# A change to a kernel

A Trainium2 kernel in raw Bass. Each change is traced through the code before it is run; then its result is given, and at the end why.

## The inputs

From the reference program:

~~~python
D_MODEL = 1024
BATCH = 1
SEQ = 256
DEPTH = 2
GRID_W = 64
CTX_LEN = 256
D_FF = 2816
MIX_W = D_MODEL
A_W = MIX_W // 2
B_W = MIX_W - A_W
GMLP_GROUPS = 4
GMLP_CH = A_W // GMLP_GROUPS
GMLP_CHUNK = 128
HGRN_HEADS = 4
HGRN_K = B_W // HGRN_HEADS
HGRN_V = B_W // HGRN_HEADS
HGRN_CHUNK = 64
IN_W = 2 * A_W + 5 * B_W
N_MOD = 9
EPS = 1e-6
POS_THETA = 10000.0
_first_inputs = first_inputs
_narrow_inputs = first_inputs
DEPTH_2 = 1
N_MEM = 256
HEAD_DIM = 64
DIL_PATTERNS = ((128, 1), (512, 4), (2048, 16))
N_GROUPS = len(DIL_PATTERNS)
ATTN_SLOTS = 4
ATTN_HEADS = N_GROUPS * ATTN_SLOTS
ATTN_WIDTH = ATTN_HEADS * HEAD_DIM
ATTN_OUT = ATTN_SLOTS * HEAD_DIM
ROT_DIM = HEAD_DIM // 4
ROPE_THETA = 500000.0
CONV_WIDTH = 768
CONV_K = 3
MEM_HEADS = 4
MEM_HEAD_DIM = 128
MEM_WIDTH = MEM_HEADS * MEM_HEAD_DIM
N_BRANCH = 3
IN_SIZES = (ATTN_WIDTH, ATTN_WIDTH, ATTN_WIDTH, CONV_WIDTH, CONV_WIDTH, CONV_WIDTH,
            MEM_WIDTH, N_BRANCH * D_MODEL)
TOP_K = 2
def setup_inputs(seed=0):
    out = dict(first_inputs(seed))
    for name, value in second_inputs(seed + 1).items():
        if name != "x":
            out[name + "_2"] = value
    return out
def setup_inputs(seed=0):
    import zlib
    import numpy as np
    out = dict(_drawn_inputs(seed))
    spreads = {}
    factors = {'g_mix_2': 3.105,
     'g_mem_2': 8.0,
     'g_qn_attn_2': 8.0,
     'g_kn_attn_2': 8.0,
     'g_qn_mem_2': 8.0,
     'g_kn_mem_2': 8.0,
     'g_ffn_2': 2.985,
     'b_router_group_2': 17.182,
     'b_router_expert_2': 24.445}
    for name, (base, spread) in spreads.items():
        noise = np.random.default_rng([zlib.crc32(name.encode()), seed]).standard_normal(out[name].shape)
        drawn = base * np.exp(spread * noise) if base else spread * noise
        out[name] = __import__('jax').numpy.asarray(drawn.astype(out[name].dtype))
    for name, factor in factors.items():
        out[name] = (out[name] * factor).astype(out[name].dtype)
    return out
~~~

## The kernel

This version passes the check below. Parts that the changes do not touch are left out, as marked.

~~~python
from contextlib import ExitStack, contextmanager
import numpy as np
import concourse.bass as bass
from concourse import mybir
F32 = mybir.dt.float32
I32 = mybir.dt.int32
ALU = mybir.AluOpType
ACT = mybir.ActivationFunctionType
AX = mybir.AxisListType.X
P = 128
D = 1024
KD = D // P
L = 256
# ... lines 14 to 17 left out
N_MOD = 9
# ... lines 19 to 21 left out
SLAB = KD * 256
# ... lines 23 to 32 left out
WORK = 24064
# ... lines 34 to 40 left out
QUAD = P // CAP
N_QUAD = N_EXP // QUAD
# ... lines 43 to 52 stand in the diff
    if stage[0] == "z" and stage[3] in HALVED_Z.get(stage[1:3], ()):
        return ("z", *stage[1:3])
    if stage[0] == "down" and stage[1:4] in HALVED_DOWN:
        return ("down", *stage[1:4])
    return None
# ... lines 58 to 60 left out
    return stage[3] in (0, 1, 2, 3, 6, 7)
# ... lines 62 to 90 left out
        before = {}
# ... lines 92 to 101 left out
def gate_up(run, pairs):
    return [(kind, *run, p) for p in pairs for kind in ("gate", "up")]
def down(run, pairs):
    out = []
    for p in pairs:
        out += [("down", *run, p, i) for i in range(len(DOWN_K))]
        out.append(("square", run[1], p, "h"))
    return out
# ... lines 110 to 117 left out
    return stage[0] in ("ada", "gate", "up", "down", "z", "wo", "mem", "in2", "proj", "out2")
def spread_out(main, side, gaps=None):
    total = sum(map(is_slab, main))
    gaps = total if gaps is None else gaps
    out, seen, done = [], 0, 0
    for stage in main:
        out.append(stage)
        if is_slab(stage):
            seen += 1
            upto = min(seen * len(side) // gaps, len(side))
            for bundle in side[done:upto]:
                out += bundle
            done = upto
    assert done == len(side)
    return out
def ada(l, first, last):
# ... lines 134 to 138 left out
def vector_ada(l, first, last):
    out = [[("vada", l, i, c)] for i in range(4 * first, 4 * last) for c in range(2)] + [[] for _ in range(5)]
    for i in range(first, last):
        end = 8 * (i - first) + 7
# ... lines 143 to 148 stand in the diff
        out += [[], [("score", l, s, hh, 0)], [("score", l, s, hh, 1), ("value", l, s, hh, 0)]]
        last = [("value", l, s, hh, 1)] + ([("inter", l, s, hh)] if l == 0 else []) + [("head", l, s, hh)]
# ... lines 151 to 157 left out
    for stage in plan:
# ... lines 159 to 166 left out
def with_halves(plan):
    before = [[] for _ in plan]
    slabs = [n for n, stage in enumerate(plan) if is_slab(stage)]
    runs = dict.fromkeys(run_of(plan[n]) for n in slabs if is_halved(plan[n]))
    for run in runs:
        mine = [i for i, n in enumerate(slabs) if run_of(plan[n]) == run]
        at = slabs[mine[0] - 4]
        if run[0] != "down":
            norm = ("norm", *run[1:], 1) if run[0] == "z" else ("norm", *run[:2], 2 * run[2])
            ready = max(n for n in range(slabs[mine[0]]) if plan[n] == norm)
            read = [n for n in range(slabs[mine[0]]) if plan[n][0] == "gmlp"]
            at = max([at, ready + 1] + ([read[-1] + 1] if run[0] == 0 and read else []))
            before[at].append(("halves", norm[2], run))
        for n, i in enumerate(mine):
            lead = 2 if n < 2 or mine[n - 2] < i - 2 else 1
            before[max(slabs[i - lead], at)].append(("combine", *plan[slabs[i]]))
    return [one for more, stage in zip(before, plan) for one in (*more, stage)]
def places(slabs):
    lent = set()
    for run in dict.fromkeys(run_of(stage) for stage in slabs if is_halved(stage)):
        mine = [k for k, stage in enumerate(slabs) if run_of(stage) == run]
        lent |= set(range(mine[0] - 3, mine[-1] + 1))
    last, used = [None] * RING, [0] * RING
# ... lines 190 to 197 left out
        last[i] = k
        if k in lent and k + 1 not in lent:
            last[LENT] = k
    name = {i: AHEAD + n for n, i in enumerate(sorted(range(RING), key=lambda i: last[i]))}
    return [(name[i], after, n) for i, after, n in rows], lender, name[LENT], {name[i]: last[i] for i in range(RING)}
def first_order():
    plan = [("ada", 0, i) for i in range(2)] + [("warm", 3), ("ada", 0, 2), ("warm", 3), ("ada", 0, 3), ("warm", 3), ("ada", 0, 4), ("turn", 0, 0), ("warm", 2)] + [("square", 1, p, "h") for p in range(4)]
# ... lines 205 to 222 stand in the diff
    z = fresh_z(0, 0, range(14))
    plan += z[:2] + [("sum", 1, "uv"), ("norm", 0, 1, 2)] + z[2:6] + [("gates", 0, 0, 0)] + z[6:10]
# ... lines 225 to 238 stand in the diff
    main = gate_up(run, range(11)) + down(run, range(4))
    plan += main[:1] + [("turn", 1, 5)] + main[1:2] + more[5:6] + main[2:3] + more[6:7] + main[3:4] + more[7:] + main[4:5]
    plan += [("turn", 1, 6)] + main[5:]
    run = (1, 1, 0)
# ... lines 243 to 246 left out
    side = [[("decay", 1, 0, 0)]] + heads(1, 0)
    plan += spread_out(gate_up(run, range(2, 11)) + down(run, range(4)), side)
    v0, v1, u0, u1, og0, og1 = fresh_z(1, 0, (4, 5, 10, 11, 12, 13))
    mem = [("mem", j) for j in range(4)]
# ... lines 251 to 259 left out
    run = (1, 0, 1)
# ... lines 261 to 266 left out
def second_order():
    slabs = [("in2", "qk", j) for j in range(6)] + [("in2", "qm", j) for j in range(2)] + [("in2", "va", j) for j in range(3)]
# ... lines 269 to 271 left out
    side = [[] for _ in slabs]
    for i in range(10):
        at = i if i < 6 else i + 1
# ... lines 275 to 284 left out
    plan = []
    for slab, more in zip(slabs, side):
# ... lines 287 to 293 left out
class Counts:
    def __init__(self, plan):
        self.slab, self.group, self.freed, self.h_norms, self.norm_at, self.residual = {}, {}, {}, {}, {}, {}
# ... lines 297 to 303 stand in the diff
        self.place, self.lender, self.lent, self.last_in = places([stage for stage in plan if is_slab(stage)])
        for n, stage in enumerate(plan):
            kind = stage[0]
# ... lines 307 to 313 stand in the diff
                groups += 1
            if is_halved(stage):
                if n in self.group:
                    assert groups < 4 or self.freed[groups - 4], (n, stage)
# ... lines 318 to 424 left out
            elif kind == "wo":
                self.d += 1
                self.freed[self.group[n]] = ("d", self.d)
                added[stage[2], stage[3]] = self.d
            elif kind == "ada":
# ... lines 430 to 445 stand in the diff
                self.sq_at[n] = squares
# ... lines 447 to 455 left out
def build(nc, a, out):
    with ExitStack() as ctx:
# ... lines 458 to 467 left out
        ones = sb("ones", [P, P])
# ... lines 469 to 471 left out
        pmt = sb("pmt", [P, 2 * 8 * P])
# ... lines 473 to 481 left out
        work = sb("work", [P, WORK])
        ps = ctx.enter_context(nc.psum_tensor("ps", [P, 8, 512], F32))
        psf = ps[:].rearrange("p b n -> p (b n)")
        off = [0]
        def shaped(v, *shape):
            names = "abcd"[:len(shape)]
            return v if len(shape) == 1 else v.rearrange(
                f"p ({' '.join(names)}) -> p {' '.join(names)}", **dict(zip(names, shape)))
# ... lines 490 to 508 left out
        states = shaped(sreg[:], 8, P)
        opart = shaped(sreg[:], 4, L)
        posi = sreg[:, 0:L].bitcast(I32)
        pm = shaped(pmt[:, 0:8 * P], 8, P)
# ... lines 513 to 519 stand in the diff
        part_sums = part(2, 5, P)
        lf_at = off[0]
# ... lines 522 to 526 left out
        uv_at = off[0]
        uu = part(4, L)
        vg = part(2, 512)
        uv = shaped(work[:, uv_at:uv_at + KD * L], KD, L)
        ex_at = off[0]
        ex = part(2, LEVELS + 2, L)
# ... lines 533 to 541 stand in the diff
        oa = part(2, L)
        om = part(4, L)
# ... lines 544 to 593 left out
        ev_d = sem("ev_d")
        turned = sem("turned")
        mod_done = sem("mod_done")
        a_full = [sem(f"a_full{i}") for i in range(len(ada_w))]
        a_free = sem("a_free")
        acc_sum = sem("acc_sum")
# ... lines 600 to 602 left out
        xsum = sem("xsum")
# ... lines 604 to 623 left out
        msum = sem("msum")
# ... lines 625 to 630 left out
        h_done = sem("h_done")
# ... lines 632 to 644 left out
        gm_out = sem("gm_out")
# ... lines 646 to 661 left out
        hsum = sem("hsum")
        oinv = sem("oinv")
        ors = sem("ors")
        bo_done = sem("bo_done")
        act_own = sem("act_own")
        dve_own = sem("dve_own")
# ... lines 668 to 742 left out
        plan = first_order()
        at = Counts(plan)
        mixed = [shaped(ring[:, at.lent, i * 8 * P:i * 8 * P + 8 * P], 4, 2, P) for i in range(2)]
        mixed4 = {l: [shaped(v[:, i * 4 * P:i * 4 * P + 4 * P], 4, P) for i in range(2)]
                  for l, v in ((False, kvs.rearrange("p a b -> p (a b)")), (True, og.rearrange("p a b -> p (a b)")))}
        halves = [shaped(work[:, uv_at + i * 4 * P:uv_at + i * 4 * P + 4 * P], 4, P) for i in range(4)]
        z_halves = [shaped(ex7[:, 2 * i:2 * i + 2, :].rearrange("p a b -> p (a b)"), 4, P) for i in range(4)]
# ... lines 750 to 755 stand in the diff
            place, _, n = at.place[k]
# ... lines 757 to 768 left out
            return [[v[:, 4 * k:4 * k + 4, t * P:t * P + P] for k in range(2)] for t in range(2)]
# ... lines 770 to 776 stand in the diff
        def stream(s):
# ... lines 778 to 802 left out
        @block.sync
# ... lines 804 to 817 stand in the diff
                    if kind == "ada":
                        l, i = stage[1:]
                        src = a["w_ada"][l * 4 * N_MOD + i]
                    elif kind in ("gate", "up"):
# ... lines 822 to 844 left out
                    place, after, _ = at.place[k]
                    if after is not None:
                        sp.wait_ge(fb_slab, after + 1)
                    sp.dma_start(ring[:, place, 0:width], src).then_inc(w_full[place - AHEAD], 16)
                    if at.slabs - 11 <= k < at.slabs - 4:
                        i = k - at.slabs + 11
                        sp.wait_ge(un_out, 16)
                        g, part = divmod((6, 7, 0, 2, 3, 4, 5)[i], QUAD)
                        if i >= 3:
                            sp.wait_ge(conv_done, 3)
                        sp.dma_start(moe_slot(QUAD * g + part), a["w_moe"][g][:, part, :]).then_inc(moe_first, 16)
            sp.dma_start(cvec[:], a["cvec"]).then_inc(cond_in, 16)
            sp.dma_start(vec[:], a["vec"]).then_inc(cond_in, 16)
            first()
            sp.wait_ge(ev_d, at.proj_at)
            sp.dma_start(moe_slot(1), a["w_moe"][0][:, 1, :]).then_inc(moe_first, 16)
            for g in range(2, MOE_SLABS // QUAD):
                if g == 3:
                    sp.wait_ge(fb_slab, at.last_in[AHEAD] + 1)
                elif g == 4:
                    sp.wait_ge(fb_slab, at.slabs)
                elif g > 5:
                    sp.wait_ge(slab_done, QUAD * (g - 3))
                dst, k = moe_group(g), (g - 1) % 4
                if g == 5:
                    sp.wait_ge(slab_done, QUAD)
                    sp.dma_start(dst[:, 0:2, :], a["w_moe"][g][:, 0:2, :]).then_inc(moe_full[k], 16)
                    sp.wait_ge(slab_done, 2 * QUAD)
                    sp.dma_start(dst[:, 2:4, :], a["w_moe"][g][:, 2:4, :]).then_inc(moe_full[k], 16)
                    continue
                if g + 1 < MOE_SLABS // QUAD:
                    sp.dma_start(dst, a["w_moe"][g]).then_inc(moe_full[k], 16)
                    continue
                for i in range(4):
                    cols = slice(i * 2 * L, i * 2 * L + 2 * L)
                    sp.dma_start(dst[:, :, cols], a["w_moe"][g][:, :, cols]).then_inc(moe_last[i], 16)
            for i, blk in enumerate(ENDS):
                sp.wait_ge(fin, i + 1)
                sp.dma_start(out[:, blk, :], xs[0][:, blk, :]).then_inc(out_in, 16)
            sp.wait_ge(out_in, 16 * len(ENDS))
        def experts(pe, S, keep_clock):
# ... lines 886 to 973 left out
            def few_tokens():
# ... lines 975 to 979 left out
                def gate_up(q, e, j):
                    g = q * QUAD + e
                    if e == 0:
                        pe.wait_ge(hg_a, q + 1)
                    if g >= 2:
                        pe.wait_ge(hv_out, g - 1)
                    w = [moe_ready(j + i) for i in range(QUAD)]
                    for k in range(KD):
                        if e == 0 and k == 4:
                            pe.wait_ge(hg_d, q + 1)
                        for i in range(QUAD):
                            last = nc.tensor.matmul(ps[i * CAP:i * CAP + CAP, g % 2, 0:256],
                                                    hg[:, q % 2, k, e * CAP:e * CAP + CAP],
                                                    w[i][:, k * 256:k * 256 + 256],
                                                    start=(k == 0), stop=(k == KD - 1), skip_group_check=True)
                    last.then_inc(slab_done, QUAD)
# ... lines 996 to 1001 left out
                def down(q, j):
                    pe.wait_ge(hv_out, QUAD * (q + 1))
                    pe.wait_ge(pick_wd, q + 1)
                    for half in range(2):
                        for k in range(4):
                            if half and k == 2 and q + 1 == N_QUAD:
                                spread_half(q, 0)
                            w = [moe_ready(j + half * QUAD + e, k) for e in range(QUAD)]
                            for e in range(QUAD):
                                last = nc.tensor.matmul(ps[e * CAP:e * CAP + CAP, 2 + half, :], hv[:, q % 2, e, k, :],
                                                        w[e][:, k * 512:k * 512 + 512],
                                                        start=(k == 0), stop=(k == 3), skip_group_check=True)
                        last.then_inc(slab_done, QUAD)
# ... lines 1015 to 1052 left out
        def _(pe):
            S = Side(pe)
# ... lines 1055 to 1057 left out
            def logit(j):
                pe.wait_ge(rw_done, 1)
                pe.wait_ge(ev_d, at.out2_at[j])
# ... lines 1061 to 1070 left out
            def first():
# ... lines 1072 to 1074 left out
                for n, stage in enumerate(plan):
                    kind = stage[0]
                    def fresh():
                        g = at.group[n]
                        if g >= 4:
                            pe.wait_ge(*evacuated(g - 4))
                        return g % 4
# ... lines 1082 to 1088 left out
                    if kind == "ada":
# ... lines 1090 to 1093 left out
                        if part == 0 and vector >= 2:
                            pe.wait_ge(ev_d, at.turn_at[divmod(vector - 2, N_MOD)])
# ... lines 1096 to 1101 left out
                        last.then_inc(fb_slab, 1)
                    elif kind == "warm":
# ... lines 1104 to 1116 stand in the diff
                        vector = stage[1] * N_MOD + stage[2]
                        pe.wait_ge(ev_a, at.ada_at[stage[1:]])
                        if stage[1:] in at.summed:
# ... lines 1120 to 1126 stand in the diff
                            continue
                        for c in range(2):
                            last = nc.tensor.matmul(ps[:, 4 + vector % 2, L + 8 * c:L + 8 * c + 8],
                                                    adab[:, vector % 2, c * P:c * P + P], v("turn", 0, 8),
                                                    start=True, stop=True, skip_group_check=True)
                        last.then_inc(turned, 1)
                    elif is_halved(stage):
                        g, piece, run = at.group[n], 0, run_of(stage)
                        if kind == "down":
                            piece = stage[5]
                        bx = g % 4
                        by = (bx + 1) % 4
# ... lines 1139 to 1142 left out
                        w, nth = weights(), at.halved[n]
# ... lines 1144 to 1146 left out
                        if kind == "down":
                            k0 = sum(DOWN_K[:piece]) // 2
                            ks = slice(k0, k0 + DOWN_K[piece] // 2)
                            up = ("up", *stage[1:4], ks.stop - 1)
                            pe.wait_ge(ev_d, at.up_at[up[1:]])
                            pe.wait_ge(hid_halved, at.hid_halves[up[1:]])
# ... lines 1153 to 1174 left out
                        pe.wait_ge(combined, nth + 1)
# ... lines 1176 to 1178 left out
                        product(by, 0, t4, a22).then_inc(fb_slab, 1)
# ... lines 1180 to 1212 left out
                    elif kind == "wo":
                        l, s, j = stage[1:]
                        pe.wait_ge(gm_out, PASS[l, s] + 1)
                        pe.wait_ge(bo_done, PASS[l, s] + 1)
# ... lines 1217 to 1241 left out
                    elif kind == "score":
# ... lines 1243 to 1246 left out
                        if t == 0:
                            if hh == 0 and p < 2:
                                pe.wait_ge(gm_out, p + 1)
# ... lines 1250 to 1304 left out
                    elif kind == "hsum":
# ... lines 1306 to 1309 left out
                        nc.tensor.matmul(ps[:, b, 0:L], ones[:], sq4[:, stage[1], :], start=True, stop=True).then_inc(hsum, 1)
# ... lines 1311 to 1344 left out
                    elif kind == "msum":
# ... lines 1346 to 1349 left out
                        last.then_inc(msum, 1)
# ... lines 1351 to 1364 left out
                    elif kind == "xsum":
# ... lines 1366 to 1374 left out
                        last.then_inc(xsum, 1)
# ... lines 1376 to 1488 left out
        def _(act):
            S = Side(act)
            slab = Tally()
# ... lines 1492 to 1497 stand in the diff
                    def done():
                        act.wait_ge(fb_slab, at.slab[n] + 1)
                        return at.group[n] % 4
# ... lines 1501 to 1510 left out
                    elif kind == "late":
                        act.wait_ge(bo_done, 3)
# ... lines 1513 to 1524 left out
                    elif kind == "ada" and stage[2] % 4 == 3:
                        act.wait_ge(fb_slab, at.slab[n] + 1)
                        vector = stage[1] * N_MOD + stage[2] // 4
                        if vector >= 2:
                            act.wait_ge(turned, vector - 1)
                        nc.scalar.activation(adab[:, vector % 2, :], ps[:, 4 + vector % 2, 0:L], ACT.Copy).then_inc(ev_a, 1)
                    elif kind == "vsum":
# ... lines 1532 to 1539 stand in the diff
                        which = at.set_of[n]
                        act.wait_ge(x_mm, at.summed_at[n] + 1)
# ... lines 1542 to 1559 left out
                    elif kind == "gate":
                        b = done()
                        nth = at.gate_at[stage[1:]][1]
# ... lines 1563 to 1565 left out
                            act.wait_ge(ev_a, at.set_read[n])
                        nc.scalar.activation(sil[:, nth % 2, :], ps[:, b, :], ACT.Silu).then_inc(ev_a, 1)
# ... lines 1568 to 1574 stand in the diff
                        s, p, where = stage[1:]
                        if at.residual[n]:
# ... lines 1577 to 1599 left out
                    elif kind == "gates":
# ... lines 1601 to 1604 left out
                        elif d == 0 and PASS[l, s]:
                            act.wait_ge(bo_done, PASS[l, s])
# ... lines 1607 to 1632 left out
                    elif kind == "memload":
                        act.wait_ge(fb_slab, at.slab[plan.index(("down", 1, 1, 0, 3, 2))] + 1)
# ... lines 1635 to 1749 left out
            act.dma_start(ones[:], a["ones"]).then_inc(ctx_in, 16)
# ... lines 1751 to 1820 left out
        def _(dve):
            S = Side(dve)
            slab = Tally()
            def own(ins):
                ins.then_inc(dve_own, 1)
                dve.wait_ge(dve_own, S.next(dve_own))
            def tt(o, i0, i1, op):
                return nc.vector.tensor_tensor(o, i0, i1, op)
            def ts(o, i0, s1, s2, op0, op1=ALU.bypass):
                return nc.vector.tensor_scalar(o, i0, s1, s2, op0, op1)
            def stt(o, i0, s, i1, op0, op1):
                return nc.vector.scalar_tensor_tensor(o, i0, s, i1, op0, op1)
            def first():
# ... lines 1834 to 1854 left out
                def halve_hid(up):
# ... lines 1856 to 1860 left out
                    if p == 0 and HALVED_DOWN.index(run):
                        before = HALVED_DOWN[HALVED_DOWN.index(run) - 1]
                        dve.wait_ge(fb_slab, at.last_halved["down", *before] + 1)
                    dve.wait_ge(ev_d, at.up_at[up[1:]])
                    tt(s1, a21, a22, add).then_inc(dve_own, 1)
                    first = S.next(dve_own)
                    tt(s3, a21, a11, sub)
                    dve.wait_ge(dve_own, first)
                    own(tt(s2, s1, a11, sub))
                    tt(s4, a12, s2, sub).then_inc(hid_halved, 1)
                for n, stage in enumerate(plan):
                    kind = stage[0]
                    def done():
                        dve.wait_ge(fb_slab, at.slab[n] + 1)
# ... lines 1875 to 1900 stand in the diff
                        dve.wait_ge(start_d, 1)
                        dve.wait_ge(start_a, 1)
                        stt(lb1[:, 2], lb1[:, 0], 0.0, lb1[:, 1], ALU.min, sub)
                        own(ts(lb1[:, 3], lb1[:, 0], -1.0, 0.0, mul, ALU.min))
# ... lines 1905 to 1922 left out
                    elif kind == "turn":
                        l, i = stage[1:]
                        nth = l * N_MOD + i
                        vector = mod[:, l, i * KD:i * KD + KD, :]
# ... lines 1927 to 1933 stand in the diff
                        last.then_inc(ev_d, 1)
                        if i in (1, 4, 7):
                            dve.wait_ge(ev_d, at.turn_at[l, i])
                            stt(gmod[:, l, i // 3], vector, 1.0, v("g_norm", (l * 3 + i // 3) * KD, KD).unsqueeze(2)
                                .to_broadcast([P, KD, 2]), add, mul).then_inc(mod_done, 1)
                        elif i in (2, 8):
                            dve.wait_ge(ev_d, at.turn_at[l, i])
                            ts(vector, vector, 0.5, None, mul).then_inc(mod_done, 1)
                    elif kind == "halves":
                        s, run = stage[1:]
                        s1, s2, s3, s4 = z_halves if run[0] == "z" else halves
                        (a11, a12), (a21, a22) = quarters_of_tokens(hs[s])
# ... lines 1946 to 1953 stand in the diff
                        own(tt(s2, s1, a11, sub))
# ... lines 1955 to 1957 left out
                    elif is_halved(stage):
                        which, bx, by = at.set_of[n], at.group[n] % 4, (at.group[n] + 1) % 4
                        five = part_sums[:, which]
                        c1, c2 = (five[:, 1:5, :].rearrange("p (c t) n -> p c t n", t=2)[:, :, t, :] for t in range(2))
# ... lines 1962 to 1968 stand in the diff
                            else:
# ... lines 1970 to 1975 left out
                        tt(five[:, 4, :], five[:, 0, :], products(by, 3), add).then_inc(dve_own, 1)
                        third = S.next(dve_own)
                        tt(five[:, 3, :], five[:, 0, :], products(by, 1), add).then_inc(dve_own, 1)
# ... lines 1979 to 1984 left out
                        if kind == "up":
                            copied, nth = at.gate_at[stage[1:]]
# ... lines 1987 to 2000 left out
                    elif kind == "up":
                        b = done()
                        l, s, j, p = stage[1:]
                        copied, nth = at.gate_at[l, s, j, p]
# ... lines 2005 to 2016 left out
                    elif kind == "wo":
                        b = done()
                        l, s, p = stage[1:]
                        dve.wait_ge(ev_d, at.turn_at[l, 5])
# ... lines 2021 to 2031 left out
                    elif kind == "inv":
                        cols = stream(stage[1])
                        dve.wait_ge(fsum, at.norm_at[n])
                        ts(rs[:, cols], ps[:, at.group[n] % 4, 0:L], 1.0 / D, EPS, mul, add).then_inc(ev_d, 1)
                        dve.wait_ge(ev_d, at.freed[at.group[n]][1])
# ... lines 2037 to 2084 left out
                    elif kind == "gmlp":
# ... lines 2086 to 2097 left out
                        tt(hs[s][:, 0:4, :], pm.rearrange("p (g t) c -> p g (t c)", g=4), uu, mul).then_inc(gm_out, 1)
                        dve.wait_ge(gm_out, p + 1)
                    elif kind == "gout":
                        dve.wait_ge(gm_read, 1)
                        dve.wait_ge(*made(1, 0, 13))
                        tt(hs[0][:, 0:4, :], pm.rearrange("p (g t) c -> p g (t c)", g=4), uu, mul).then_inc(gm_out, 1)
                        dve.wait_ge(gm_out, 3)
                    elif kind == "decay":
# ... lines 2106 to 2113 left out
                        for lev in range(6):
                            m = 1 << lev
                            src_e, src_l = early_late(blocks(bb, m), d)
                            keys, _ = early_late(blocks(ex[:, 0, lev, :], m), d)
                            _, queries = early_late(blocks(ex[:, 1, lev, :], m), d)
# ... lines 2119 to 2122 left out
                        keys, _ = early_late(blocks(ex[:, 0, 6, :], 64), d)
                        _, queries = early_late(blocks(ex[:, 1, 6, :], 64), d)
# ... lines 2125 to 2144 left out
                    elif kind == "mnorm":
                        dve.wait_ge(msum, 1)
                        ts(rs[:, L:T2], ps[:, at.group[n] % 4, 0:L], 1.0 / D, EPS, mul, add).then_inc(ev_d, 1)
                        dve.wait_ge(ev_d, at.freed[at.group[n]][1])
                        nc.vector.reciprocal(rs[:, L:T2], rs[:, L:T2]).then_inc(minv, 1)
                        dve.wait_ge(mrs, 1)
                        for k in range(KD):
                            stt(hid[:, k, :], hid[:, k, :], v("g_mem", k), rs[:, L:T2], mul, mul).then_inc(mh_done, 1)
# ... lines 2153 to 2211 left out
                    elif kind == "hsum":
                        hh = stage[1]
                        dve.wait_ge(hsum, hh + 1)
                        ts(r4[:, hh, :], ps[:, at.group[n] % 4, 0:L], 1.0 / P, EPS, mul, add).then_inc(ev_d, 1)
                        dve.wait_ge(ev_d, at.freed[at.group[n]][1])
                        nc.vector.reciprocal(r4[:, hh, :], r4[:, hh, :]).then_inc(oinv, 1)
                    elif kind == "hmul":
# ... lines 2219 to 2224 left out
                        if hh == 3:
                            last.then_inc(bo_done, 1)
                        else:
                            own(last)
                    elif kind == "osum":
# ... lines 2230 to 2240 left out
                        tt(hs[s][:, 4:8, :], hs[s][:, 4:8, :], og, mul).then_inc(bo_done, 1)
# ... lines 2242 to 2248 left out
                    elif kind == "xnorm":
                        b = at.group[n] % 4
                        both = tmp2[:, 0, 0, :]
                        dve.wait_ge(xsum, 1)
                        own(ts(rs[:, 0:L], ps[:, b, 0:L], 1.0 / D, EPS, mul, add))
                        own(ts(both, rs[:, 0:L], EPS, None, mul))
                        stt(both, ps[:, b, L:T2], 1.0 / D, both, mul, add).then_inc(ev_d, 1)
                        dve.wait_ge(ev_d, at.freed[at.group[n]][1])
# ... lines 2257 to 2449 left out
            def few_tokens():
# ... lines 2451 to 2466 left out
                def turned(g):
# ... lines 2468 to 2472 left out
                def outputs(j):
                    dve.wait_ge(slab_done, moe_0 + j + 2 * QUAD)
                    parts = 2 if j + 2 * QUAD == MOE_SLABS else 1
# ... lines 2476 to 2514 left out
        def _(pool):
            S = Side(pool)
            def minus(o, i0, i1):
                return nc.gpsimd.tensor_tensor(o, i0, i1, ALU.subtract)
            for stage in plan:
                if stage[0] == "combine":
                    slab_n = plan.index(stage[1:])
                    k, nth = at.slab[slab_n], at.halved[slab_n]
# ... lines 2523 to 2536 left out
                if stage[0] == "times":
                    l, s, hh = stage[1:]
                    pool.wait_ge(dec_out, 8 * PASS[l, s] + 2 * hh + 1)
                    for lev in range(7):
                        m = 1 << lev
                        for d in range(2):
                            keys, _ = early_late(blocks(ex[:, 0, lev, :], m), d)
                            k_in, _ = early_late(blocks(kk[:, d, hh, :], m), d)
# ... lines 2545 to 2654 left out
def kernel(**inputs):
# ... lines 2656 to 2664 left out
    got = r.results[0]["result"]
    return np.ascontiguousarray(got.transpose(1, 0, 2).reshape(D, L).T).reshape(1, L, D)
~~~

## The check

Each version is built for the chip and then run in the instruction-level simulator with its race detector on. The run must end, and the outputs must be finite and agree with the reference within bounds. A version can fail by a data race, a semaphore race, a deadlock, NaN or inf, wrong values, a read of memory that it has not written, or a refusal by the build. The simulator fills memory that was never written with NaN and refuses most reads of bytes that still belong to an earlier tile.

## Change 1, to the kernel above

~~~diff
--- before.py
+++ after.py
@@ -43,10 +43,11 @@
 MOE_SLOTS = 16
 MOE_SLABS = 6 * N_EXP
 ENDS = (slice(0, 4), slice(4, 6), slice(6, 8))
-HALVED = {(0, 0, 1): range(1, 11), (1, 0, 0): range(1, 11), (1, 0, 1): range(2, 11)}
+HALVED = {(0, 1, 0): range(6, 11), (0, 0, 1): range(1, 11), (1, 0, 0): range(1, 11), (1, 0, 1): range(2, 11)}
 HALVED_Z = {}
-HALVED_DOWN = []
+HALVED_DOWN = [(0, 1, 0), (0, 0, 1), (1, 0, 0), (1, 0, 1)]
 LENT = 4
+A_GAPS = 15
 def run_of(stage):
     if stage[0] in ("gate", "up") and stage[4] in HALVED.get(stage[1:4], ()):
         return stage[1:4]
@@ -143,6 +144,19 @@
         out[end + 3].append(("vsum", l, i))
         out[end + 5].append(("turn", l, i))
     return out
+def join_ada(*parts):
+    out = list(parts[0])
+    for more in parts[1:]:
+        for i in range(5):
+            more[i] = out[len(out) - 5 + i] + more[i]
+        out = out[:len(out) - 5] + more
+    return out
+def beside(scan, pieces, first, phase):
+    out = [list(bundle) for bundle in scan]
+    out[first - 1].append(("prime", phase))
+    for i, bundle in enumerate(pieces):
+        out[first + i * (len(out) - first) // len(pieces)] += bundle
+    return out
 def heads(l, s):
     out = [[("decay", l, s, 1)], [("times", l, s, 0)]]
     for hh in range(4):
@@ -205,18 +219,20 @@
     plan += [("ada", 0, 5), ("warm", 2), ("sum", 1, "h"), ("inv", 1), ("ada", 0, 6), ("warm", 4), ("ada", 0, 7), ("norm", 0, 1, 0), ("warm", 3)]
     plan += [("turn", 0, 1), ("warm", 5), ("consts",)]
     run = (0, 1, 0)
-    side = vector_ada(0, 2, 9)
+    side = vector_ada(0, 2, 5)
+    side[0].insert(0, ("prime", 0))
     side[4] += [("bounds",)]
     side[8] += [("rope",)]
     side[12] += [("square", 0, p, "h") for p in range(4)]
     side[16] += [("sum", 0, "h"), ("norm", 0, 0, 0)]
-    plan += spread_out(gate_up(run, range(11)) + down(run, range(4)), side)
+    plan += spread_out(gate_up(run, range(11)) + down(run, range(4)), side, A_GAPS)
     run = (0, 0, 0)
     plan += gate_up(run, [0])[:1] + [("sum", 1, "h"), ("norm", 0, 1, 1)]
     plan += gate_up(run, [0, 1])[1:]
     z = fresh_z(0, 1, range(14))
     plan += z[:6] + [("gates", 0, 1, 0)] + z[6:10] + [("gates", 0, 1, 1)] + z[10:12] + [("vnorm", 0, 1)] + z[12:]
     side = [[("gmlp", 0, 1), ("decay", 0, 1, 0)]] + heads(0, 1) + [[("osquare", 0, 1)], [("osum", 0, 1)]]
+    side = beside(side, vector_ada(0, 5, 8), 2, 1)
     plan += spread_out(gate_up(run, range(2, 11)) + down(run, range(4)), side, 28)
     wo = project(0, 1)
     plan += wo[:2] + [("sum", 0, "h"), ("norm", 0, 0, 1)] + wo[2:]
@@ -225,14 +241,15 @@
     plan += [("gates", 0, 0, 1)] + z[10:12] + [("vnorm", 0, 0)] + z[12:]
     run = (0, 1, 1)
     side = [[("gmlp", 0, 0), ("decay", 0, 0, 0)]] + heads(0, 0) + [[("osquare", 0, 0)], [("osum", 0, 0)]]
+    side = beside(side, join_ada(vector_ada(0, 8, 9), vector_ada(1, 0, 3)), 2, 2)
     plan += spread_out(gate_up(run, range(11)) + down(run, range(4)), side, 30)
     plan += project(0, 0)
-    more = [("ada", 1, i) for i in range(8)]
+    more = [("ada", 1, i) for i in range(12, 20)]
     plan += more[:2] + [("sum", 0, "uv"), ("inv", 0)] + more[2:5] + [("norm", 0, 0, 2)]
     run = (0, 0, 1)
-    side = [[("turn", 1, 0)]] + [[stage] for stage in more[5:]] + [[("turn", 1, 1)]] + [[] for _ in range(8)]
+    side = [[("turn", 1, 3)]] + [[stage] for stage in more[5:]] + [[("turn", 1, 4)]] + [[] for _ in range(8)]
     side[11] += [("sum", 1, "h"), ("norm", 1, 1, 0)]
-    plan += spread_out(gate_up(run, range(11)), side) + spread_out(down(run, range(4)), vector_ada(1, 2, 5))
+    plan += spread_out(gate_up(run, range(11)), side) + down(run, range(4))
     more = [("ada", 1, i) for i in range(20, 28)]
     plan += more[:2] + [("sum", 0, "h"), ("inv", 0)] + more[2:5] + [("norm", 1, 0, 0)]
     run = (1, 0, 0)
@@ -297,7 +314,8 @@
         self.gate_at, self.up_at, self.in2_at, self.z_at, self.ada_at, self.turn_at, self.sq_at, self.add_at = {}, {}, {}, {}, {}, {}, {}, {}
         self.slabs = self.a = self.d = self.norms = groups = gates = squares = adds = inverses = 0
         last_norm, last_sum, added, open_at, added_at = {}, {}, {}, {}, {}
-        self.ada_slab, self.summed, self.out2_at = {}, {}, {}
+        self.ada_piece, self.ada_next, self.primed, self.phase_of, uses = {}, {}, {}, {}, [0] * 4
+        self.summed, self.out2_at = {}, {}
         self.halved, self.halved_slab, self.last_halved, self.halves_at, self.sums_at = {}, [], {}, {}, {}
         self.summed_at, self.set_of, self.set_free, self.hid_halves = {}, {}, {}, {}
         set_freed, set_read, self.set_read = [0, 0], [0, 0], {}
@@ -307,7 +325,7 @@
             if is_slab(stage):
                 self.slab[n] = self.slabs
                 self.slabs += 1
-            if kind in ("gate", "up", "z", "wo", "mem", "msum", "xsum", "sum", "hsum", "in2", "proj", "out2") or (kind == "down" and stage[5] == 0):
+            if kind in ("gate", "up", "z", "wo", "mem", "msum", "xsum", "sum", "hsum", "in2", "proj", "out2") or (kind == "down" and stage[5] == 0) or kind == "vsum":
                 assert groups < 4 or self.freed[groups - 4], (n, stage)
                 self.group[n] = groups
                 self.freed[groups] = None
@@ -430,16 +448,31 @@
                 if stage[2] % 4 == 3:
                     self.a += 1
                     self.ada_at[stage[1], stage[2] // 4] = self.a
+            elif kind == "prime":
+                phase, phase_at = stage[1], len(self.ada_piece)
+                self.primed[phase] = []
             elif kind == "vada":
-                if stage[3] == 0:
-                    self.ada_slab[stage[1:3]] = len(self.ada_slab)
+                places_of = 4 if phase == 0 else 2
+                k = len(self.ada_piece)
+                if k - phase_at >= places_of:
+                    self.ada_next[k - places_of] = stage[1:]
+                else:
+                    self.primed[phase].append(stage[1:])
+                buffer = (k - phase_at) % places_of
+                self.ada_piece[stage[1:]] = (k, buffer, uses[buffer])
+                uses[buffer] += 1
+                self.phase_of[stage[1], stage[2] // 4] = phase
             elif kind == "vsum":
                 self.a += 1
                 self.ada_at[stage[1:]] = self.a
                 self.summed[stage[1:]] = len(self.summed)
+                open_at[stage[1:]] = self.group[n]
             elif kind == "turn":
                 self.d += 1
                 self.turn_at[stage[1:]] = self.d
+                if stage[1:] in self.summed:
+                    self.group[n] = open_at[stage[1:]]
+                    self.freed[self.group[n]] = ("d", self.d)
             elif kind == "square":
                 squares += 1
                 self.residual[n] = added.get((stage[1], stage[2]), 0)
@@ -513,7 +546,6 @@
         pms = shaped(pmt[:, 8 * P:10 * P], 2, P)
         adab = shaped(pmt[:, 10 * P:14 * P], 2, L)
         ckt = shaped(pmt[:, 10 * P:14 * P], 2, 2, P)
-        adac = shaped(pmt[:, 0:8 * P], 2, 2, L)
         gm = shaped(glamask[:, 0:8 * P], 8, P)
         ksum = shaped(glamask[:, 8 * P:16 * P], 4, L)
         hid = part(KF, L)
@@ -533,9 +565,10 @@
         sq4 = shaped(work[:, ex_at:ex_at + 4 * L], 4, L)
         r4 = shaped(work[:, ex_at + 4 * L:ex_at + 8 * L], 4, L)
         bb = part(L)
-        ada_w = [work[:, at0:at0 + SLAB] for at0 in (lf_at, lf_at + SLAB, lf_at + 2 * SLAB, ex_at)]
+        ada_w = [work[:, at0:at0 + 4 * L] for at0 in (uv_at, uv_at + 4 * L, ex_at, ex_at + 4 * L)]
         ex7 = part(8, L)
         kvs = part(8, P)
+        adac = shaped(kvs.rearrange("p a b -> p (a b)"), 2, 2, L)
         sil = part_sums[:, :, 1:5, :].rearrange("p a b c -> p a (b c)")
         acc = [shaped(work[:, ex_at + SLAB:ex_at + 2 * SLAB], 2, 4 * L), shaped(ex7.rearrange("p a b -> p (a b)"), 2, 4 * L)]
         off[0] = 0
@@ -750,6 +783,8 @@
         hid_of = hid.rearrange("p (k e) c -> p k e c", e=2)
         hid_sums = [shaped(work[:, lf_at + i * KF // 2 * P:lf_at + (i + 1) * KF // 2 * P], KF // 2, P) for i in range(4)]
         assert lf_at + 2 * KF * P <= uv_at
+        def acc_of(vector):
+            return 1 if at.phase_of[vector] else at.summed[vector] % 2
         def ring_place(k):
             return at.place[k][0]
         def loaded(k):
@@ -770,7 +805,7 @@
         def mixed_of(stage, nth):
             m = mixed[nth % 2]
             n = DOWN_K[stage[5]] // 2 if stage[0] == "down" else 4
-            return m[:, 0:n, 0, :], m[:, 0:n, 1, :], mixed4[run_of(stage) in ((0, 1, 0), (1, 1, 0))][nth % 2][:, 0:n, :]
+            return m[:, 0:n, 0, :], m[:, 0:n, 1, :], mixed4[run_of(stage)[-3:] in ((0, 1, 0), (1, 1, 0))][nth % 2][:, 0:n, :]
         def evacuated(g):
             engine, count = at.freed[g]
             return (ev_a if engine == "a" else ev_d), count
@@ -804,14 +839,6 @@
         def _(sp):
             def first():
                 for n, stage in enumerate(plan):
-                    if stage[0] == "vada" and stage[3] == 0:
-                        l, i = stage[1:3]
-                        k = at.ada_slab[l, i]
-                        if k >= len(ada_w):
-                            sp.wait_ge(a_free, k - len(ada_w) + 1)
-                        if l:
-                            sp.wait_ge(bo_done, 2)
-                        sp.dma_start(ada_w[k % len(ada_w)], a["w_ada"][l * 4 * N_MOD + i]).then_inc(a_full[k % len(ada_w)], 16)
                     if not is_slab(stage):
                         continue
                     kind, width = stage[0], SLAB
@@ -1104,13 +1131,12 @@
                         pe.wait_ge(ctx_in, 32)
                         keep_clock(ps[:, 3, 0:P], stage[1])
                     elif kind == "vsum":
-                        vector = stage[1] * N_MOD + stage[2]
-                        pe.wait_ge(a_free, 4 * at.summed[stage[1:]] + 4)
-                        pe.wait_ge(ev_d, at.turn_at[divmod(vector - 2, N_MOD)])
+                        b = fresh()
+                        pe.wait_ge(a_free, 8 * at.summed[stage[1:]] + 8)
                         for r in range(2):
                             for q in range(4):
-                                last = nc.tensor.matmul(ps[32 * q:32 * q + 32, 4 + vector % 2, r * L:r * L + L], ones[:, 0:32],
-                                                        acc[at.summed[stage[1:]] % 2][:, r, q * L:q * L + L],
+                                last = nc.tensor.matmul(ps[32 * q:32 * q + 32, b, r * L:r * L + L], ones[:, 0:32],
+                                                        acc[acc_of(stage[1:])][:, r, q * L:q * L + L],
                                                         start=(r == 0), stop=(r == 1), skip_group_check=True)
                         last.then_inc(acc_sum, 1)
                     elif kind == "turn":
@@ -1120,7 +1146,7 @@
                             for c in range(2):
                                 for r in range(2):
                                     o = 8 * c + 4 * r
-                                    last = nc.tensor.matmul(ps[:, 6 + vector % 2, o:o + 4], adac[:, vector % 2, r, c * P:c * P + P],
+                                    last = nc.tensor.matmul(ps[:, at.group[n] % 4, o:o + 4], adac[:, vector % 2, r, c * P:c * P + P],
                                                             v("turn", 0, 8).rearrange("p (q r) -> p q r", r=2)[:, :, 0],
                                                             start=True, stop=True, skip_group_check=True)
                             last.then_inc(turned, 1)
@@ -1492,6 +1518,10 @@
             def own(ins):
                 ins.then_inc(act_own, 1)
                 act.wait_ge(act_own, S.next(act_own))
+            def load_piece(piece):
+                l, i, c = piece
+                buffer = at.ada_piece[piece][1]
+                act.dma_start(ada_w[buffer], a["w_ada"][l * 4 * N_MOD + i, :, c * 4 * L:c * 4 * L + 4 * L]).then_inc(a_full[buffer], 16)
             def first():
                 for n, stage in enumerate(plan):
                     kind = stage[0]
@@ -1532,8 +1562,18 @@
                         vector = stage[1] * N_MOD + stage[2]
                         act.wait_ge(acc_sum, at.summed[stage[1:]] + 1)
                         act.wait_ge(turned, vector - 1)
-                        nc.scalar.activation(adac[:, vector % 2, :, :], ps[:, 4 + vector % 2, :].rearrange("p (r n) -> p r n", r=2),
+                        nc.scalar.activation(adac[:, vector % 2, :, :], ps[:, at.group[n] % 4, :].rearrange("p (r n) -> p r n", r=2),
                                              ACT.Copy).then_inc(ev_a, 1)
+                    elif kind == "prime":
+                        if stage[1]:
+                            act.wait_ge(gm_out, stage[1])
+                        for piece in at.primed[stage[1]]:
+                            load_piece(piece)
+                    elif kind == "vada":
+                        k = at.ada_piece[stage[1:]][0]
+                        if k in at.ada_next:
+                            act.wait_ge(a_free, k + 1)
+                            load_piece(at.ada_next[k])
                     elif is_halved(stage) and not sums_follow(stage):
                         continue
                     elif is_halved(stage):
@@ -1568,7 +1608,7 @@
                     elif kind == "z":
                         b = done()
                         if stage[3] == 0 and stage[1:3] in ((0, 1), (1, 0)):
-                            act.wait_ge(turned, N_MOD if stage[1] == 0 else 2 * N_MOD - 2)
+                            act.wait_ge(turned, 5 if stage[1] == 0 else 2 * N_MOD - 2)
                         dst, func = z_target(stage)
                         nc.scalar.activation(dst, ps[:, b, :].rearrange("p (c n) -> p c n", c=2), func).then_inc(ev_a, 1)
                     elif kind == "square":
@@ -1875,26 +1915,25 @@
                         return at.group[n] % 4
                     if kind == "vada":
                         l, i, c = stage[1:]
-                        k, (i, part) = at.ada_slab[l, i], divmod(i, 4)
+                        k, buffer, use = at.ada_piece[l, i, c]
+                        i, part = divmod(i, 4)
                         nth = at.summed[l, i]
-                        total = acc[nth % 2]
-                        w = ada_w[k % len(ada_w)].rearrange("p (k n) -> p k n", k=2)
+                        total, w = acc[acc_of((l, i))], ada_w[buffer]
                         if k == 0:
                             dve.wait_ge(silu_c, 1)
-                        if part == c == 0 and nth >= 2:
+                        if part == c == 0 and at.phase_of[l, i]:
+                            dve.wait_ge(acc_sum, nth)
+                        elif part == c == 0 and nth >= 2:
                             dve.wait_ge(acc_sum, nth - 1)
-                        dve.wait_ge(a_full[k % len(ada_w)], 16 * (k // len(ada_w) + 1))
+                        dve.wait_ge(a_full[buffer], 16 * (use + 1))
                         for r in range(2):
                             by = cvec[:, 2 * part + c, r:r + 1]
                             if part == c == 0:
-                                last = ts(total[:, r, :], w[:, c, :], by, None, mul)
+                                last = ts(total[:, r, :], w, by, None, mul)
                             else:
-                                last = stt(total[:, r, :], w[:, c, :], by, total[:, r, :], mul, add)
-                        if c == 0:
-                            own(last)
-                        else:
-                            last.then_inc(a_free, 1)
-                            dve.wait_ge(a_free, k + 1)
+                                last = stt(total[:, r, :], w, by, total[:, r, :], mul, add)
+                        last.then_inc(a_free, 1)
+                        dve.wait_ge(a_free, k + 1)
                     elif kind == "bounds":
                         lb = v("lb", 0, 16).rearrange("p (d l c) -> p d l c", d=2, l=2)
                         tt(lb1[:, 0], lb[:, :, 1, :], lb[:, :, 0, :], sub).then_inc(start_d, 1)
@@ -1927,7 +1966,7 @@
                         bias = v("b_ada", nth * KD, KD)
                         dve.wait_ge(turned, nth + 1)
                         for c in range(2):
-                            got = (ps[:, 6 + nth % 2, 8 * c:8 * c + 8].rearrange("p (r q) -> p q r", q=4) if (l, i) in at.summed else
+                            got = (ps[:, at.group[n] % 4, 8 * c:8 * c + 8].rearrange("p (r q) -> p q r", q=4) if (l, i) in at.summed else
                                    ps[:, 4 + nth % 2, L + 8 * c:L + 8 * c + 8].rearrange("p (q r) -> p q r", q=4))
                             last = tt(vector.rearrange("p (q c) r -> p q c r", c=2)[:, :, c, :], got,
                                       bias.rearrange("p (q c) -> p q c", c=2)[:, :, c:c + 1].to_broadcast([P, 4, 2]), add)
@@ -1946,8 +1985,8 @@
                         before = [r for r, i in at.halves_at.items() if i < at.halves_at[run] and (r[0] == "z") == (run[0] == "z")]
                         if before:
                             dve.wait_ge(fb_slab, at.last_halved[before[-1]] + 1)
-                        if run == ("z", 0, 1):
-                            dve.wait_ge(acc_sum, at.summed[0, N_MOD - 1] + 1)
+                        if run[0] == "z":
+                            dve.wait_ge(acc_sum, at.summed[{("z", 0, 1): (0, 4), ("z", 0, 0): (0, 7), ("z", 1, 0): (1, 2)}[run]] + 1)
                         dve.wait_ge(h_done, 8 * at.h_norms[n])
                         own(tt(s1, a21, a22, add))
                         tt(s3, a21, a11, sub)
@@ -1962,7 +2001,7 @@
                         to1, to2 = c1, c2
                         if kind == "z" and copied_z(stage):
                             if stage[3] == 0 and stage[1:3] in ((0, 1), (1, 0)):
-                                dve.wait_ge(turned, N_MOD if stage[1] == 0 else 2 * N_MOD - 2)
+                                dve.wait_ge(turned, 5 if stage[1] == 0 else 2 * N_MOD - 2)
                             dst = z_target(stage)[0]
                             if stage[3] < 4:
                                 to1, to2 = (dst[:, :, t * P:t * P + P] for t in range(2))
~~~

### Trace

1. The hunks in order.
 - Constants: `HALVED` gains `(0, 1, 0): range(6, 11)`, `HALVED_DOWN` gets four runs, and `A_GAPS = 15` is new.
 - `join_ada` and `beside` merge the adaptation pieces into the scan bundles.
 - Plan: run (0,1,0) carries vectors (0,2) to (0,4). The scan beside (0,0,0) carries (0,5) to (0,7). The scan beside (0,1,1) carries (0,8) and (1,0) to (1,2). TensorE takes (1,3) and (1,4).
 - `Counts`: `vsum` opens a PSUM group and its `turn` frees it. `ada_piece`, `ada_next`, `primed` and `phase_of` are new.
 - Memory: `adac` moves from `pmt` to `kvs`. `ada_w` becomes four buffers of 4 * L words, at `uv_at`, `uv_at + 4 * L`, `ex_at` and `ex_at + 4 * L`.
 - `acc_of` chooses the accumulator, and `mixed_of` slices `run_of(stage)[-3:]`.
 - The sync-queue loads are removed, and ScalarE issues them at `prime` and `vada`.
 - PE `vsum` and `turn`, ACT `vsum`, and DVE `turn` use `at.group[n] % 4`.
 - DVE `vada` counts `a_free` per piece. The `turned` and `acc_sum` waits around z and halves are changed.

2. Turn order. `turned` is matched by vector number, so the turns must come in sequence. The plan gives 0,1 then 2..4, 5..7, 8, 9..11, and then 12 and 13 for `("turn", 1, 3)` and `("turn", 1, 4)`, with `range(12, 20)` as the slabs of those two. ACT waits `turned >= vector - 1`, so the copy parity in `adac` and `adab` is safe. This closes.

3. Piece counters. Phase 0 has i = 8..19 and c = 0,1, so 24 pieces. k = 0..3 are primed into buffers 0..3. At k = 0, ACT waits `a_free >= 1` and loads piece 4 into buffer 0. DVE then waits `a_full[0] >= 16 * (1 + 1)` = 32. Each buffer has one semaphore and at most one load in flight. The last trip, k = 23, has no `ada_next`. `vsum` nth = 0 waits `a_free >= 8`, and nth = 2 waits 24. These close.

4. PSUM of the sums. `vsum` writes 32-partition quadrants: r = 0 with start in columns 0..255, then r = 1 without start in 256..511. By the Trainium skill's PSUM page a first matmul clears the whole bank's bits over its quadrants, so r = 1 overwrites. The turn writes columns 0..15 of the same bank after `ev_a`. The group is freed by the turn's `ev_d`, and `fresh()` waits on it. In run (0,1,0) the last vsum is bundle 26 and its turn is bundle 28. By 14*29//15 = 27 and 15*29//15 = 29, one slab (gate 7) lies between them, so four groups are not exhausted. This closes.

5. Could DVE and PE block each other in phases 1 and 2? DVE waits `acc_sum >= nth` at piece index 8 of the side list, while PE's vsum stands at index 10. ACT stops at index 8 as well, on `a_free`. The length of the scan list depends partly on left-out lines. With 27 bundles, index 8 falls in bundle 2 + 8*25//29 = 8 and index 10 in bundle 10. PE then needs only results from before bundle 7. No cycle shows in the printed lines.

6. Moving `adac` to `kvs`. Run (0,1,0) takes `mixed4[True]`, which is `og`, so halved work in phase 0 does not meet `adac`. Whether the scan uses `kvs` or `ex7` stands in left-out lines, so no finding rests on it.

7. Phase 0 buffers against `halves`. The views are `ada_w[0] = work[uv_at : uv_at + 1024]` and `ada_w[1] = work[uv_at + 1024 : uv_at + 2048]`. The other user is `halves = [... work[:, uv_at + i * 4 * P : uv_at + i * 4 * P + 4 * P] ...]` for i = 0..3, which is 4 * 512 words, exactly `uv_at` to `uv_at + 2048`. The question is whether both are live together in run (0,1,0), which is newly halved.

8. Place of the `halves` stage. `with_halves` takes `mine[0]` as the first halved slab. For `range(6, 11)` that is gate 6, the 13th slab of the run. `at = slabs[mine[0] - 4]` is the 9th slab, gate 4. The norm (0,1,0) stands before the run. The `gmlp` list before this point is empty, so nothing pushes `at` later. The stage stands just before gate 4.

9. Place of the pieces. The side has 24 + 5 = 29 bundles and `spread_out(..., A_GAPS)` uses 15 gaps. After slab 1, 29//15 = 1 bundle is out. After slab 8, 8*29//15 = 15 are out, so pieces 0..14 stand before `halves`. After slab 13 there are 25. Pieces 15..23 therefore come after `halves`. Their buffers are k % 4: pieces 16 and 20 use buffer 0, and pieces 17 and 21 use buffer 1.

10. Machine order at that point. ACT runs `wait_ge(a_free, 13)` at piece 12 and then `load_piece` of piece 16 into buffer 0. At piece 13 it waits 14 and loads piece 17 into buffer 1. Both stand before `halves` in the plan. DVE reaches `halves` for (0,1,0), selects `halves` because `run[0]` is 0, and waits only for earlier halves of its kind and for `h_done`. It then issues `own(tt(s1, a21, a22, add))`, s3, s2 and the rest into words `uv_at` to `uv_at + 2047`. Does any wait order these writes with the two DMAs? DVE's waits on `a_full[0]` for piece 16 come later, in its own `vada`. The piece 14 wait is on `a_full[2]`. Nothing orders them.

11. Could another wait close it? Pieces 20 and 21 are loaded after pieces 16 and 17 are consumed, again into the words that PE must read as halves for gate 6 to up 10. ACT's only wait there is `a_free`, which says nothing of PE's reads. So the overlap recurs on every schedule, and even a lucky order replaces weights with token sums or the reverse. The changed z wait on `acc_sum` covers only `run[0] == "z"`.

12. Other halved memory. `hid_sums` lies at `lf_at` with `assert lf_at + 2 * KF * P <= uv_at`, so it is clear of the new `ada_w`. Phases 1 and 2 wait `gm_out` before priming `uu` and `vg`, and runs (0,0,0) and (0,1,1) are not halved, so that reuse does not repeat the fault.

13. Weighing. The counters and banks close. The fault is the shared `uv_at` region in run (0,1,0): ScalarE-queued DMA loads of pieces 16 and 17 against VectorE's halves writes, with no ordering, and loads of pieces 20 and 21 into words that TensorE must still read. With a race detector on, the expected first report is a data race there. Wrong values would only be its consequence.

Verdict before the run: it fails with a data race (chance of passing: 7 in 100).

### Result

The version failed with a data race.

~~~text
RaceCondition: Single-core race (core 0)
WRITE(work) without proper synchronization with prior op WRITE(work) that updates a_full0 to 80, but this WRITE only waited on a_full0 >= 64. The prior op is SDMA packets on HWDGE queue of Activation (qActDynamicHW) engines 0,1,2,3,4,5,6,7,8,9,10,11,12,13,14,15 (#28 on engine 0).
Prior Instruction I-16119 : ACT DMACopy wait:S[a_free]>=13 out=[dt.float32@work_set+14080:[[24064, 128], [1, 1024]]] in=[dt.float32@in_w_ada_set+4194304:[[2048, 128], [1, 1024]]] queue=qActDynamicHW mode=Copy oob_is_err=True cce_op=AluOpType.bypass single_packet=False ant_dge_precooked=True  update:S[a_full0]+=16
Current Instruction I-18281 : DVE TensorTensor wait:S[h_done]>=8 out=[dt.float32@work_set+14080:[[24064, 128], [1, 512]]] in=[dt.float32@ring_set+4224:[[16384, 128], [256, 4], [1, 128]], dt.float32@ring_set+5248:[[16384, 128], [256, 4], [1, 128]]] op=AluOpType.add  update:S[dve_own]++1
~~~

## Trying a fix

Step 10 found this: I-16119, after `a_free` >= 13, is piece 16 raising `a_full0` to 80, and I-18281 is `s1` at the same word 14080, `uv_at`. Phase 0 must avoid `halves`; its two buffers at `ex_at` suffice, so pieces should alternate there.

~~~diff
--- before.py
+++ after.py
@@ -453,5 +453,5 @@
                 self.primed[phase] = []
             elif kind == "vada":
-                places_of = 4 if phase == 0 else 2
+                places_of = 2
                 k = len(self.ada_piece)
                 if k - phase_at >= places_of:
@@ -459,5 +459,5 @@
                 else:
                     self.primed[phase].append(stage[1:])
-                buffer = (k - phase_at) % places_of
+                buffer = (k - phase_at) % places_of + (2 if phase == 0 else 0)
                 self.ada_piece[stage[1:]] = (k, buffer, uses[buffer])
                 uses[buffer] += 1
~~~

Phase 0 then loads only buffers 2 and 3, below `acc[0]` at `ex_at + SLAB`, and `halves` owns its words. ScalarE loads piece k + 2 after `a_free` reaches k + 1, so each wait points back in the plan. `uses` keeps the counts, and buffers 0 and 1 start fresh in phase 1. The risk is a second fault: the scan's left-out uses of `kvs` and `ex7`, or the newly halved down products. Chance of passing: 60 in 100.

The patched version deadlocked.

~~~text
DeadlockException: Deadlock detected!
simulate(): machine quiescent with 52 timeline(s) still parked — deadlock:
  core 0 I-16394: parked on SemWait { wait: SyncWait { sync_type: semaphore, id: 114, ant_name: Some("a_free"), wait_mode: sem_ge_imm, wait_value: Some(41), wait_reg: None }, receive_overhead_ns: 4 }
  core 0 I-18910: parked on SemWait { wait: SyncWait { sync_type: semaphore, id: 115, ant_name: Some("acc_sum"), wait_mode: sem_ge_imm, wait_value: Some(5), wait_reg: None }, receive_overhead_ns: 11 }
  core 0 I-218: parked on SemWait { wait: SyncWait { sync_type: semaphore, id: 105, ant_name: Some("fb_slab"), wait_mode: sem_ge_imm, wait_value: Some(80), wait_reg: None }, receive_overhead_ns: 0 }
[cut]
~~~

### A second try, on top of the first

The first race is gone; a deadlock that it hid now shows. The message is cut. I-18910 waits `acc_sum` >= 5, I-16394 `a_free` >= 41. By `nth`, 5 is vector (0,7) and its first piece is k = 40. In phase 1 that is index 16, while `out[end + 3]` puts the `vsum` of (0,6) at 15 + 3 = 18. VectorE and ScalarE stop at 16; TensorE likely needs scan or slab work of theirs from between. Step 5 tested only index 8. The change's single accumulator, `dve.wait_ge(acc_sum, nth)`, set it off. Each `vsum` must precede the next vector's first piece in the plan. `acc[0]` lies inside `ex`, so a second accumulator is no cure. Phase 2 has the same slip; phase 0 alternates accumulators and keeps its places.

~~~diff
--- before.py
+++ after.py
@@ -138,10 +138,10 @@
         ended = i // 4 if i % 4 == 3 else None
     return out + ([[("turn", l, ended)]] if ended is not None else [])
-def vector_ada(l, first, last):
+def vector_ada(l, first, last, sum_at=3, turn_at=5):
     out = [[("vada", l, i, c)] for i in range(4 * first, 4 * last) for c in range(2)] + [[] for _ in range(5)]
     for i in range(first, last):
         end = 8 * (i - first) + 7
-        out[end + 3].append(("vsum", l, i))
-        out[end + 5].append(("turn", l, i))
+        out[end + sum_at].append(("vsum", l, i))
+        out[end + turn_at].append(("turn", l, i))
     return out
 def join_ada(*parts):
@@ -233,5 +233,5 @@
     plan += z[:6] + [("gates", 0, 1, 0)] + z[6:10] + [("gates", 0, 1, 1)] + z[10:12] + [("vnorm", 0, 1)] + z[12:]
     side = [[("gmlp", 0, 1), ("decay", 0, 1, 0)]] + heads(0, 1) + [[("osquare", 0, 1)], [("osum", 0, 1)]]
-    side = beside(side, vector_ada(0, 5, 8), 2, 1)
+    side = beside(side, vector_ada(0, 5, 8, 0, 1), 2, 1)
     plan += spread_out(gate_up(run, range(2, 11)) + down(run, range(4)), side, 28)
     wo = project(0, 1)
@@ -242,5 +242,5 @@
     run = (0, 1, 1)
     side = [[("gmlp", 0, 0), ("decay", 0, 0, 0)]] + heads(0, 0) + [[("osquare", 0, 0)], [("osum", 0, 0)]]
-    side = beside(side, join_ada(vector_ada(0, 8, 9), vector_ada(1, 0, 3)), 2, 2)
+    side = beside(side, join_ada(vector_ada(0, 8, 9, 0, 1), vector_ada(1, 0, 3, 0, 1)), 2, 2)
     plan += spread_out(gate_up(run, range(11)) + down(run, range(4)), side, 30)
     plan += project(0, 0)
~~~

Each sum now follows its eighth piece and precedes the next vector, so the `acc_sum` wait points back in the plan. The turn comes one bundle later: with 27 scan bundles, at most two slabs open groups between, below the limit of three. Turn order and the join stay right. The left-out scan lines may still use `kvs` or `ex7`, so a further fault is possible. Chance of passing: 66 in 100.

The patched version passed the check.

The runs confirm that the race and the deadlock are gone under the check; the patched version was not run on a chip. The patch cures both. It gives up phase 0's four-buffer lookahead and, in phases 1 and 2, the bundles between a vector's last piece and its `vsum`; the next vector's pieces already waited for that sum. Phase 2's reorder was not tested alone.

"Phase 0 must avoid `halves`": loading and consuming pieces 16, 17, 20 and 21 before `halves` would serve too. "Each wait points back in the plan" is true of the piece loads only: phase 1's `acc_sum` wait did not. "Each `vsum` must precede": (0,6)'s first piece preceded its predecessor's sum, yet passed. What TensorE lacked, and the 27 bundles, rest on left-out lines.

## Why change 1 failed

A DMA's completion semaphore shows that all its data has landed only at the full count. The Trainium skill's DMA page states that rule, and the message shows the count that was not waited for. VectorE had waited for the earlier loads of the buffer, not for the one in flight. That wait alone would not have cured it, since piece 16 is read only after `halves`.

A chip would be harmed (not run): either piece 16's weights or the sums are lost, and piece 20's load overwrites the sums again. Before the change, run (0,1,0) had no halved slabs.

The second fault's rule: an engine that stops in program order for a later-placed stage deadlocks if that stage needs work behind the stop. Before the change every vector alternated between two accumulators and waited only for `nth - 1`, a sum one vector older.

The trace in hindsight. The verdict was right. Steps 7 to 10 decided it: the shared words, `halves` before gate 4, pieces 0 to 14 out, and piece 16 issued on `a_free` 13 with no VectorE wait.

Step 5's "PE then needs only results from before bundle 7" was a guess over left-out lines, made for the first pair alone. The first try's run deadlocked one vector later, so the step's conclusion does not hold for the whole phase. Step 13, which names one fault, misses this one. Step 6 left the `kvs` reuse open; the patched version keeps `adac` there, which settles it under the check.

To carry over. When a stage borrows scratch words that a prefetch ring also uses, count which loads are in flight or still unread at that stage, and which are issued before the last read of the borrowed words. When two accumulators become one, check for every vector, not only the first pair, that the sum stands before the piece that waits for it, or needs nothing from behind that wait.
